# A change to a kernel

A Trainium2 kernel in Tile for eight cores. Each change is traced through the code before it is run; then its result is given, and at the end why.

## The inputs

From the reference program:

~~~python
D_MODEL = 1024
BATCH = 1
SEQ = 256
DEPTH = 2
CHUNK = 64
N_EVEN = (DEPTH + 1) // 2
N_ODD = DEPTH // 2
CONV_DIM = D_MODEL // 2
SHORT_CONV_K = 3
HGRN_WIDTH = D_MODEL // 2
HGRN_HEAD_DIM = 128
HGRN_HEADS = HGRN_WIDTH // HGRN_HEAD_DIM
IN_SPLITS = [CONV_DIM, 2 * CONV_DIM, 3 * CONV_DIM,
             3 * CONV_DIM + HGRN_WIDTH, 3 * CONV_DIM + 2 * HGRN_WIDTH,
             3 * CONV_DIM + 3 * HGRN_WIDTH]
IN_PROJ_DIM = 3 * CONV_DIM + 4 * HGRN_WIDTH
CONF_K = 31
D_FF = 2816
N_EXPERTS = 8
TOP_K = 2
D_FF_EXPERT = 3584
EPS = 1e-6
kernel_name = "hybrid_shortconv_hgrn2_conformer_moe"
_drawn_inputs = setup_float32
def setup_float32(seed: int = 0) -> dict:
    key = jax.random.key(0)
    ks = jax.random.split(key, 32)
    D = D_MODEL
    nrm = lambda k, shape, fan_in: jax.random.normal(k, shape, jnp.float32) * (fan_in ** -0.5)
    gain = lambda k, shape: 1.0 + 0.02 * jax.random.normal(k, shape, jnp.float32)
    small = lambda k, shape: 0.01 * jax.random.normal(k, shape, jnp.float32)
    return {
        'x': jax.random.normal(ks[0], (BATCH, SEQ, D), jnp.float32),
        'ev_norm_mix': gain(ks[1], (N_EVEN, D)),
        'ev_w_in': nrm(ks[2], (N_EVEN, D, IN_PROJ_DIM), D),
        'ev_conv_w': nrm(ks[3], (N_EVEN, SHORT_CONV_K, CONV_DIM), SHORT_CONV_K),
        'hgrn_lower_bounds': 0.1 * jax.random.normal(ks[4], (DEPTH + 1, HGRN_WIDTH), jnp.float32),
        'ev_gnorm': gain(ks[5], (N_EVEN, HGRN_HEAD_DIM)),
        'ev_w_out': nrm(ks[6], (N_EVEN, D, D), D),
        'ev_norm_ffn': gain(ks[7], (N_EVEN, D)),
        'ev_ffn_w1': nrm(ks[8], (N_EVEN, D, D_FF), D),
        'ev_ffn_w3': nrm(ks[9], (N_EVEN, D, D_FF), D),
        'ev_ffn_w2': nrm(ks[10], (N_EVEN, D_FF, D), D_FF),
        'od_norm_mix': gain(ks[11], (N_ODD, D)),
        'od_w_pw1': nrm(ks[12], (N_ODD, D, 2 * D), D),
        'od_b_pw1': small(ks[13], (N_ODD, 2 * D)),
        'od_w_dw': nrm(ks[14], (N_ODD, CONF_K, D), CONF_K),
        'od_b_dw': small(ks[15], (N_ODD, D)),
        'od_ln_g': gain(ks[16], (N_ODD, D)),
        'od_ln_b': small(ks[17], (N_ODD, D)),
        'od_w_pw2': nrm(ks[18], (N_ODD, D, D), D),
        'od_b_pw2': small(ks[19], (N_ODD, D)),
        'od_norm_ffn': gain(ks[20], (N_ODD, D)),
        'od_router': nrm(ks[21], (N_ODD, D, N_EXPERTS), D),
        'od_moe_w1': nrm(ks[22], (N_ODD, N_EXPERTS, D, D_FF_EXPERT), D),
        'od_moe_w3': nrm(ks[23], (N_ODD, N_EXPERTS, D, D_FF_EXPERT), D),
        'od_moe_w2': nrm(ks[24], (N_ODD, N_EXPERTS, D_FF_EXPERT, D), D_FF_EXPERT),
        'final_norm': gain(ks[25], (D,)),
    }
def setup_float32(seed=0):
    import zlib
    import numpy as np
    out = dict(_drawn_inputs(seed))
    spreads = {}
    factors = {'ev_norm_ffn': 2.796,
     'od_b_pw1': 26.824,
     'od_b_dw': 3.247,
     'od_ln_b': 38.491,
     'od_b_pw2': 5.549,
     'od_norm_ffn': 2.941,
     'final_norm': 22.2,
     'od_ln_g': 2.863,
     'ev_gnorm': 2.939}
    for name, (base, spread) in spreads.items():
        noise = np.random.default_rng([zlib.crc32(name.encode()), seed]).standard_normal(out[name].shape)
        drawn = base * np.exp(spread * noise) if base else spread * noise
        out[name] = __import__('jax').numpy.asarray(drawn.astype(out[name].dtype))
    for name, factor in factors.items():
        out[name] = (out[name] * factor).astype(out[name].dtype)
    return out
def setup_inputs():
    return {k: jnp.asarray(v).astype(jnp.bfloat16) for k, v in setup_float32(0).items()}
~~~

## The kernel

This version passes the check below.

~~~python
from concourse import mybir
import concourse.bass as bass
S8 = ("core_a", "core_b", "hbm")
F32 = mybir.dt.float32
F16 = mybir.dt.float16
BF16 = mybir.dt.bfloat16
I32 = mybir.dt.int32
AF = mybir.ActivationFunctionType
OP = mybir.AluOpType
EPS = 1e-6
def input_shard_spec():
    return {
        "ev_w_out": (None, None, S8),
        "ev_ffn_w1": (None, None, S8),
        "ev_ffn_w3": (None, None, S8),
        "ev_ffn_w2": (None, S8, None),
        "od_moe_w1": (None, S8, None, None),
        "od_moe_w3": (None, S8, None, None),
        "od_moe_w2": (None, S8, None, None),
    }
def kernel(tc, ins, outs):
    nc = tc.nc
    G = [list(range(8))]
    V, A, P, T, SP = nc.vector, nc.scalar, nc.gpsimd, nc.tensor, nc.sync
    pid = nc.partition_id()
    head = pid // 2
    G0, G1, G2, G3, G4 = 1, 1, 1, 8, 9
    def mm(out, lhsT, rhs, start, stop, **kw):
        return T.matmul(out, lhsT=lhsT, rhs=rhs, start=start, stop=stop, **kw)
    with (
        tc.sbuf_pool(name="sb", bufs=1) as sb,
        tc.psum_pool(name="ps", bufs=8) as pp,
    ):
        class Region:
            def __init__(self, base, size):
                self.base, self.size, self.cur = base, size, 0
            def at(self, off, size):
                return Region(self.base + off, size)
            def __call__(self, shape, dt, name):
                n = 1
                for d in shape[1:]:
                    n *= d
                n = (n * mybir.dt.size(dt) + 31) // 32 * 32
                assert self.cur + n <= self.size, (name, self.cur, n, self.size)
                t = sb.tile(list(shape), dt, name=name, offset=self.base + self.cur)
                self.cur += n
                return t
        HT = 3584
        rA = Region(0, 32 * HT)
        rB = Region(32 * HT, 57344)
        rH = Region(172032, 16384)
        rK = Region(188416, 212800 - 188416)
        rS1 = rA.at(16 * HT, 16 * HT)
        rF, rC = rA.at(28 * HT, 2 * HT), rA.at(30 * HT, 2 * HT)
        rX = rH.at(0, 16384)
        q0, q1, q2, q3 = (rB.at(14336 * i, 14336) for i in range(4))
        home = {}
        for reg, names in (
            (q0, "w13 wo xo"), (q1, "w2f pw1 Yg"), (q2, "dg Pf uT"), (q3, "H1 sqh Pr up cv Cg"),
            (rF, "zz0 zz1 st ss pr"), (rC, "Rh Rht zc sc_ tc_"),
            (rK, "wr wrb yT h1s h1o h2s H2 nbg iota ltri"),
            (rH, "pw2"), (rX, "xt onesf maskf"),
        ):
            for n in names.split():
                home[n] = reg
        cur = [rS1]
        def AL(shape, dt, name):
            return home.get(name, cur[0])(shape, dt, name)
        def bank(name, dt=F32):
            return pp.tile([128, 512 if dt == F32 else 1024], dt, tag="b", name=name)
        xt = AL([128, 2, 1024], BF16, "xt")
        for t in range(2):
            SP.dma_start(out=xt[:, t, :], in_=ins["x"][0, 128 * t:128 * t + 128, :])
        Vg = rX([128, 128], BF16, "Vg")
        V.memset(Vg[:], 0.0)
        A.dma_start(out=Vg[0:8, :], in_=ins["ev_norm_mix"][0].rearrange("(k p) -> k p", p=128))
        A.preload_act_table_set("natural_log_exp_and_others")
        identf = rK([128, 128], F32, "identf")
        P.memset(identf[:], 1.0)
        P.affine_select(out=identf[:], in_=identf[:], pattern=[[1, 128]], compare_op=OP.is_equal, fill=0.0, base=0, channel_multiplier=-1)
        identb = rK([128, 128], BF16, "identb")
        V.tensor_copy(identb[:], identf[:])
        ident16 = rK([128, 128], F16, "ident16")
        V.tensor_copy(ident16[:], identf[:])
        ones = rK([128, 128], BF16, "ones")
        V.memset(ones[:], 1.0)
        onesm = rK([128, 128], BF16, "onesm")
        V.memset(onesm[:], 1.0 / 1024)
        onesf = AL([128, 256], F32, "onesf")
        V.memset(onesf[:], 1.0)
        epst = rK([128, 1], F32, "epst")
        V.memset(epst[:], EPS)
        maskf = AL([128, 384], F32, "maskf")
        P.memset(maskf[:], 1.0)
        for c0, n, in ((0, 256), (256, 128)):
            P.affine_select(out=maskf[:, c0:c0 + n], in_=maskf[:, c0:c0 + n], pattern=[[1, n]], compare_op=OP.is_ge, fill=0.0, base=0, channel_multiplier=-1)
        warmb = bank("warmb")
        def warm(n, after):
            with tc.issue_after(after.ins):
                for _ in range(n):
                    mm(warmb[:].rearrange("p (a b) -> p a b", a=4), ones[:], ones[:].unsqueeze(1).broadcast_to([128, 4, 128]), True, True)
        def rstd(out, ss, n, tmp):
            A.activation(tmp, ss, AF.Ln, bias=epst[0:tmp.shape[0], :], scale=1.0 / n)
            return A.activation(out, tmp, AF.Exp, scale=-0.5)
        def sigm(out, z, tmp, scale=1.0, negbias=0.0):
            A.activation(tmp, z, AF.Exp, scale=-scale, bias=negbias)
            A.activation(tmp, tmp, AF.Ln, bias=1.0)
            A.activation(out, tmp, AF.Exp, scale=-1.0)
        for _ in range(6):
            mm(warmb[:].rearrange("p (a b) -> p a b", a=4), ones[:], ones[:].unsqueeze(1).broadcast_to([128, 4, 128]), True, True)
        Vr = rX([128, 128], BF16, "Vr")
        V.memset(Vr[:], 0.0)
        A.dma_start(out=Vr[98:101, :], in_=ins["hgrn_lower_bounds"][:, bass.ds(head * 128, 128)])
        A.dma_start(out=Vr[101:102, 64:128], in_=ins["ev_gnorm"][:, bass.ds((pid % 2) * 64, 64)])
        A.dma_start(out=Vr[102:105, 0:64], in_=ins["ev_conv_w"][0, :, bass.ds(pid * 64, 64)])
        Vq = rX([128, 128], BF16, "Vq")
        V.memset(Vq[:], 0.0)
        for i, n in enumerate(["ev_norm_ffn", "od_norm_mix", "od_ln_g", "od_ln_b", "od_b_pw2", "od_norm_ffn"]):
            P.dma_start(out=Vq[8 * i + 8:8 * i + 16, :], in_=ins[n][0].rearrange("(k p) -> k p", p=128))
        P.dma_start(out=Vq[56:64, :], in_=ins["final_norm"][:].rearrange("(k p) -> k p", p=128))
        P.dma_start(out=Vq[64:95, :], in_=ins["od_w_dw"][0, :, bass.ds(pid * 128, 128)])
        P.dma_start(out=Vq[95:96, :], in_=ins["od_b_dw"][:, bass.ds(pid * 128, 128)])
        P.dma_start(out=Vq[96:97, :], in_=ins["od_b_pw1"][:, bass.ds(pid * 128, 128)])
        P.dma_start(out=Vq[97:98, :], in_=ins["od_b_pw1"][:, bass.ds(pid * 128 + 1024, 128)])
        win = ins["ev_w_in"][0]
        def wload(t, off, n):
            SP.dma_start(out=t, in_=win[:, bass.ds(off, n)].rearrange("(k p) n -> p k n", p=128))
        wf = AL([128, 8, 128], BF16, "wf")
        wload(wf[:], head * 128 + 2048, 128)
        wq = AL([128, 8, 128], BF16, "wq")
        wload(wq[:], head * 128 + 1536, 128)
        wi = AL([128, 8, 128], BF16, "wi")
        wload(wi[:, :, 0:64], pid * 64 + 2624 - (pid % 2) * 128, 64)
        wload(wi[:, :, 64:128], pid * 64 + 2560, 64)
        wac = AL([128, 8, 128], BF16, "wac")
        wload(wac[:, :, 0:64], pid * 64, 64)
        wload(wac[:, :, 64:128], pid * 64 + 1024, 64)
        wbg = AL([128, 8, 128], BF16, "wbg")
        wload(wbg[:, :, 0:64], pid * 64 + 512, 64)
        wload(wbg[:, :, 64:128], pid * 64 + 3072, 64)
        bulk = []
        gates = []
        def bload(out, in_):
            d = SP.dma_start(out=out, in_=in_)
            sync = mybir.DependencyInfo(mybir.DependencyClass.Sync, mybir.DependencyReason.DATA)
            if bulk:
                tc.add_manual_dep(d.ins, bulk[-1].ins.name, mybir.DependencyInfo(mybir.DependencyClass.NoSync, mybir.DependencyReason.DATA), reason="bulk order")
            if len(bulk) >= 3:
                tc.add_manual_dep(d.ins, bulk[-3].ins.name, sync, reason="bulk window")
            while gates:
                tc.add_manual_dep(d.ins, gates.pop().ins.name, sync, reason="bulk gate")
            bulk.append(d)
        wo = AL([128, 8, 128], BF16, "wo")
        for h in range(2):
            bload(wo[64 * h:64 * h + 64], ins["ev_w_out"][0, 512 * h:512 * h + 512, :].rearrange("(r p) n -> p r n", p=64))
        w13 = AL([128, 8, 2, 352], BF16, "w13")
        for j, n in enumerate(["ev_ffn_w1", "ev_ffn_w3"]):
            bload(w13[:, :, j, :], ins[n][0].rearrange("(k p) n -> p k n", p=128))
        w2f = AL([128, 3, 1024], BF16, "w2f")
        bload(w2f[:, 0:2, :], ins["ev_ffn_w2"][0, 0:256, :].rearrange("(k p) n -> p k n", p=128))
        bload(w2f[0:96, 2, :], ins["ev_ffn_w2"][0, 256:352, :])
        W13 = {}
        W2 = [None] * 28
        w2t = {}
        def wpiece(q, w, kp):
            t = rA.at((8 * q + 4 * w + kp) * HT, HT)([128, 2, 896], BF16, f"wm{q}{w}{kp}")
            src = ins["od_moe_w3" if w else "od_moe_w1"][0, 0]
            bload(t[:], src[256 * kp:256 * kp + 256, 896 * q:896 * q + 896].rearrange("(k p) n -> p k n", p=128))
            for k in range(2):
                W13[q, w, 2 * kp + k] = t[:, k, :]
        def w2piece(q, a):
            if a == 0:
                w2t[q] = rB.at(14336 * q, 14336)([128, 7, 1024], BF16, f"wm2{q}")
            n = 1 if a > 3 and q == 3 else min(2, 7 - a)
            f = 7 * q + a
            bload(w2t[q][:, a:a + n, :], ins["od_moe_w2"][0, 0][128 * f:128 * f + 128 * n, :].rearrange("(k p) n -> p k n", p=128))
            for c in range(n):
                W2[f + c] = w2t[q][:, a + c, :]
        todo = []
        for kind, q in (("13", 0), ("13", 1), ("2", 0), ("13", 2), ("2", 1), ("13", 3), ("2", 2), ("2", 3)):
            if kind == "13":
                todo += [(wpiece, (q, w, kp)) for w in range(2) for kp in range(4)]
            else:
                todo += [(w2piece, (q, a)) for a in ((0, 2, 4, 5, 6) if q == 3 else (0, 2, 4, 6))]
        def wpieces(n):
            for _ in range(n):
                fn, args = todo.pop(0)
                fn(*args)
        wpieces(1)
        xg = AL([128, 8, 256], F16, "xg")
        pv = bank("pv", BF16)
        T.transpose(pv[:, 0:128], Vg[:], identb[:])
        gm = rK([128, 8], F32, "gm")
        x_ = V.tensor_copy(gm[:], pv[:, 0:8])
        dgx = [AL([128, 128], F32, f"dgx{t}") for t in range(2)]
        junk = AL([128, 1024], BF16, "junk")
        sx = rK([128, 2], F32, "sx")
        for t in range(2):
            A.activation(junk[:], xt[:, t, :], AF.Square, accum_out=sx[:, t:t + 1])
        rx = rK([128, 2], F32, "rx")
        rstd(rx[:], sx[:], 1024, sx[:])
        for kb in range(2):
            pt = bank("pt", BF16)
            for kk in range(4):
                for t in range(2):
                    T.transpose(pt[:, kk * 256 + t * 128:kk * 256 + t * 128 + 128], xt[:, t, (kb * 4 + kk) * 128:(kb * 4 + kk) * 128 + 128], identb[:])
            for kk in range(4):
                k = kb * 4 + kk
                if k == 6:
                    for t in range(2):
                        with tc.issue_after(x_.ins):
                            x_ = V.tensor_scalar_mul(dgx[t][:], identf[:], rx[:, t:t + 1])
                with tc.issue_after(x_.ins):
                    x_ = V.tensor_scalar_mul(xg[:, k, :], pt[:, kk * 256:kk * 256 + 256], gm[:, k:k + 1])
        pv = bank("pv", BF16)
        T.transpose(pv[:, 0:128], Vr[:], identb[:])
        VS = rK([128, 128], F32, "VS")
        xo = AL([128, 2, 128], BF16, "xo")
        def proj(w, name):
            p = bank(name)
            for k in range(8):
                mm(p[:, 0:256], w[:, k, :], xg[:, k, :], k == 0, k == 7)
            return p
        pR = bank("pR")
        pf = bank("pf")
        for k in range(4):
            mm(pf[:, 0:256], wf[:, k, :], xg[:, k, :], k == 0, False)
        for t in range(2):
            mm(pR[:, 128 * t:128 * t + 128], onesf[:, 0:128], dgx[t][:], True, True)
        for k in range(4, 8):
            mm(pf[:, 0:256], wf[:, k, :], xg[:, k, :], False, k == 7)
        Rb_ = AL([128, 256], F32, "Rb_")
        A.activation(Rb_[:], pR[:, 0:256], AF.Copy)
        Rb = Rb_[:]
        psc = bank("psc")
        with tc.issue_after(x_.ins):
            v_ = V.tensor_copy(VS[:], pv[:, 0:128])
        R2 = AL([128, 256], F32, "R2")
        P.tensor_tensor(out=R2[0:64, :], in0=Rb[0:64, :], in1=Rb[0:64, :], op=OP.mult)
        lbm = rK([128, 1], F32, "lbm")
        V.tensor_tensor(out=lbm[:], in0=VS[:, 98:99], in1=VS[:, 99:100], op=OP.max)
        V.tensor_tensor(out=lbm[:], in0=lbm[:], in1=VS[:, 100:101], op=OP.max)
        lbe = rK([128, 3], F32, "lbe")
        lbe_ = V.tensor_scalar(out=lbe[:], in0=VS[:, 98:101], scalar1=lbm[:], scalar2=None, op0=OP.subtract)
        lbs = rK([128, 1], F32, "lbs")
        A.activation(lbe[:], lbe[:], AF.Exp, accum_out=lbs[:])
        V.reciprocal(lbs[:], lbs[:])
        lb = rK([128, 1], F32, "lb")
        V.tensor_tensor(out=lb[:], in0=lbe[:, 0:1], in1=lbs[:], op=OP.mult)
        oml = rK([128, 1], F32, "oml")
        V.tensor_scalar(out=oml[:], in0=lb[:], scalar1=-1.0, scalar2=1.0, op0=OP.mult, op1=OP.add)
        noml = rK([128, 1], F32, "noml")
        noml_ = V.tensor_scalar(out=noml[:], in0=lb[:], scalar1=1.0, scalar2=None, op0=OP.subtract)
        pq = proj(wq, "pq")
        pvv = bank("pvv")
        for t in range(2):
            for k in range(8):
                mm(pvv[:, t * 128:t * 128 + 128], xg[:, k, t * 128:t * 128 + 128], wi[:, k, :], k == 0, k == 7)
        iota = AL([128, 256], F16, "iota")
        P.iota(iota[:], pattern=[[1, 256]], base=0, channel_multiplier=0, allow_small_or_imprecise_dtypes=True)
        onec = rK([128, 1], F32, "onec")
        P.memset(onec[:], 1.0)
        ltri = AL([128, 128], F32, "ltri")
        P.memset(ltri[:], 1.0)
        P.affine_select(out=ltri[:], in_=ltri[:], pattern=[[1, 128]], compare_op=OP.is_gt, fill=0.0, base=0, channel_multiplier=-1)
        pac = proj(wac, "pac")
        pbg = proj(wbg, "pbg")
        def et(name, shape=(128, 256), dt=F32):
            return AL(shape, dt, name)
        zf = et("zf")
        with tc.issue_after(lbe_.ins):
            zf_ = V.tensor_tensor(out=zf[:], in0=pf[:, 0:256], in1=Rb, op=OP.mult)
        with tc.issue_after(zf_.ins), tc.issue_after(noml_.ins):
            V.memset(psc[64:128, 0:384], 0.0)
            V.tensor_copy(xo[:], xt[:, :, bass.ds(pid * 128, 128)])
        tf = et("tf")
        sg = et("sg")
        sigm(sg[:], zf[:], tf[:])
        lf = et("lf")
        A.activation(lf[:], sg[:], AF.Ln, scale=oml[:], bias=lb[:])
        bb = et("bb")
        V.tensor_tensor_scan(bb[:], onesf[:], lf[:], 0.0, op0=OP.mult, op1=OP.add)
        kk_ = et("kk_")
        V.tensor_scalar(out=kk_[:], in0=sg[:], scalar1=noml[:], scalar2=oml[:], op0=OP.mult, op1=OP.add)
        bb4 = bb[:].rearrange("p (c l) -> p c l", l=64)
        nanc = et("nanc", (128, 4))
        V.tensor_scalar_mul(nanc[:].unsqueeze(2), bb4[:, :, 31:32], -1.0)
        D1 = et("D1", (128, 4, 64))
        V.tensor_tensor(out=D1[:], in0=bb4, in1=bb4[:, :, 31:32].broadcast_to([128, 4, 64]), op=OP.subtract)
        E2 = et("E2")
        A.activation(E2[:], D1[:].rearrange("p c l -> p (c l)"), AF.Exp, scale=-1.0)
        qn = et("qn")
        V.tensor_tensor(out=qn[:], in0=pq[:, 0:256], in1=Rb, op=OP.mult)
        kt = et("kt")
        V.tensor_tensor(out=kt[:], in0=kk_[:], in1=E2[:], op=OP.mult)
        Eq = et("Eq", (128, 4, 256))
        qs = et("qs", (128, 4, 256))
        for c in range(4):
            eq_ = A.activation(Eq[:, c, 64 * c:], bb[:, 64 * c:], AF.Exp, bias=nanc[:, c:c + 1])
            q_ = V.tensor_tensor(out=qs[:, c, 64 * c:], in0=qn[:, 64 * c:], in1=Eq[:, c, 64 * c:], op=OP.mult)
        vs = et("vs", (128, 2, 128))
        with tc.issue_after(eq_.ins):
            for t in range(2):
                A.activation(vs[:, t, :], pvv[:, t * 128:t * 128 + 128], AF.Copy, scale=rx[:, t:t + 1])
        with tc.issue_after(q_.ins):
            zbg = et("zbg")
            z_ = V.tensor_tensor(out=zbg[:], in0=pbg[:, 0:256], in1=Rb, op=OP.mult)
        for c in range(4):
            t, h = c // 2, c % 2
            n = 256 - 64 * c
            c1 = 256 * (t + 1) - 128 * t
            mm(psc[64 * h:64 * h + 64, c1 - n:c1], kt[:, 64 * c:64 * c + 64], qs[:, c, 64 * c:], True, True)
        sm = et("sm", (128, 384))
        with tc.issue_after(z_.ins):
            sm_ = V.tensor_tensor(out=sm[:], in0=psc[:, 0:384], in1=maskf[:], op=OP.mult)
        yT = et("yT", dt=F16)
        with tc.issue_after(sm_.ins):
            sgg = et("sgg")
            gt_ = et("gt_")
            sigm(sgg[64:128, :], zbg[64:128, :], gt_[64:128, :])
            ax2 = et("ax2")
            V.tensor_tensor(out=ax2[0:64, :], in0=pac[0:64, 0:256], in1=R2[0:64, :], op=OP.mult)
            cx = et("cx", (128, 258))
            V.memset(cx[0:64, 0:2], 0.0)
            V.tensor_tensor(out=cx[0:64, 2:258], in0=ax2[0:64, :], in1=pac[64:128, 0:256], op=OP.mult)
            cva = et("cva")
            cvb = et("cvb")
            cv_ = A.activation(cva[0:64, :], cx[0:64, 2:258], AF.Copy, scale=VS[0:64, 104:105])
            V.scalar_tensor_tensor(out=cvb[0:64, :], in0=cx[0:64, 1:257], scalar=VS[0:64, 103:104], in1=cva[0:64, :], op0=OP.mult, op1=OP.add)
            V.scalar_tensor_tensor(out=cva[0:64, :], in0=cx[0:64, 0:256], scalar=VS[0:64, 102:103], in1=cvb[0:64, :], op0=OP.mult, op1=OP.add)
            wg = et("wg")
            V.scalar_tensor_tensor(out=wg[64:128, :], in0=zbg[64:128, :], scalar=VS[64:128, 101:102], in1=sgg[64:128, :], op0=OP.mult, op1=OP.mult)
            V.tensor_tensor(out=yT[0:64, :], in0=cva[0:64, :], in1=zbg[0:64, :], op=OP.mult)
        po = bank("po")
        mm(po[:, 0:256], vs[:, 0, :], sm[:, 0:256], True, False, skip_group_check=True)
        mm(po[:, 128:256], vs[:, 1, :], sm[:, 256:384], False, True, skip_group_check=True)
        osq = et("osq", dt=BF16)
        with tc.issue_after(cv_.ins):
            A.activation(osq[:], po[:, 0:256], AF.Square)
        pso = bank("pso")
        last_po = T.matmul(pso[:, 0:256], lhsT=ones[:], rhs=osq[:], start=True, stop=True)
        pv2 = bank("pv2", BF16)
        T.transpose(pv2[:, 0:128], Vq[:], identb[:])
        VT = rK([128, 128], F32, "VT")
        Ro = et("Ro")
        Rot = et("Rot")
        ro_ = rstd(Ro[:], pso[:, 0:256], 128, Rot[:])
        with tc.issue_after(ro_.ins):
            A.activation(VT[:], pv2[:, 0:128], AF.Copy)
        orn = et("orn")
        V.tensor_tensor(out=orn[64:128, :], in0=po[64:128, 0:256], in1=wg[64:128, :], op=OP.mult)
        last_y = V.tensor_tensor(out=yT[64:128, :], in0=orn[64:128, :], in1=Ro[64:128, :], op=OP.mult)
        def allgather(dst, src, pat="R p f -> S p R f", sizes=None):
            with tc.collective(replica_groups=G, shared_outs=[dst], sems=1) as cc:
                inc = cc.remote_dma_broadcast_einops(dst, src, remote_sem=cc.sems[0], repeat=pat, sizes=sizes)
                cc.wait_inc(cc.sems[0], inc, acquire=[dst])
        def alltoall(dst, src):
            with tc.collective(replica_groups=G, shared_outs=[dst], sems=1) as cc:
                inc = cc.remote_dma_broadcast_einops(dst, src, remote_sem=cc.sems[0], rearrange="R p S c -> S p R c")
                cc.wait_inc(cc.sems[0], inc, acquire=[dst])
        def halves(dst, src, **pat):
            with tc.collective(replica_groups=G, shared_outs=dst, sems=2) as cc:
                inc = [cc.remote_dma_broadcast_einops(dst[h], src[h], remote_sem=cc.sems[h], **pat) for h in range(2)]
                for h in range(2):
                    cc.wait_inc(cc.sems[h], inc[h], acquire=[dst[h]])
        GATHER = dict(repeat="R p f -> S p R f")
        SCATTER = dict(rearrange="R p S c -> S p R c")
        cur[0] = None
        Yg = AL([128, 2, 8, 128], F16, "Yg")
        halves([Yg[:, 0], Yg[:, 1]], [yT[:, 0:128], yT[:, 128:256]], **GATHER)
        with tc.issue_after(last_y.ins), tc.issue_after(ro_.ins):
            for k in range(8):
                wv = w13[:, k].rearrange("p j n -> p (j n)")
                if k < 5:
                    V.tensor_scalar_mul(wv.bitcast(F16), wv, VT[:, 8 + k:9 + k])
                else:
                    A.activation(wv.bitcast(F16), wv, AF.Copy, scale=VT[:, 8 + k:9 + k])
        warm(8, last_po)
        gates.append(last_y)
        wpieces(G0)
        h1s = et("h1s", dt=F16)
        h1o = et("h1o")
        for h in range(2):
            ph = bank("ph")
            mm(ph[:, 0:128], xo[:, h, :], identb[:], True, False)
            for r in range(8):
                i_ = mm(ph[:, 0:128], wo[:, r, :], Yg[:, h, r, :], False, r == 7)
            c_ = V.tensor_copy(h1s[:, 128 * h:128 * h + 128], ph[:, 0:128])
            A.activation(h1o[:, 128 * h:128 * h + 128], ph[:, 0:128], AF.Copy)
        warm(6, i_)
        gates.append(c_)
        dg = AL([128, 31, 128], BF16, "dg")
        def diag(j0, j1, after):
            with tc.issue_after(after.ins):
                V.tensor_tensor(out=dg[:, j0:j1, :], in0=identb[:].unsqueeze(1).broadcast_to([128, j1 - j0, 128]), in1=VT[:, 64 + j0:64 + j1].unsqueeze(2).broadcast_to([128, j1 - j0, 128]), op=OP.mult)
        pw1 = AL([128, 8, 2, 128], BF16, "pw1")
        for j in range(2):
            bload(pw1[:, :, j, :], ins["od_w_pw1"][0, :, bass.ds(pid * 128 + 1024 * j, 128)].rearrange("(k p) n -> p k n", p=128))
        wrb = AL([128, 8, 8], BF16, "wrb")
        bload(wrb[:], ins["od_router"][0].rearrange("(k p) n -> p k n", p=128))
        pw2 = AL([128, 8, 1024], BF16, "pw2")
        for h in range(4):
            bload(pw2[:, 2 * h:2 * h + 2, :], ins["od_w_pw2"][0, 256 * h:256 * h + 256, :].rearrange("(k p) n -> p k n", p=128))
        wpieces(G1)
        wr = AL([128, 8, 8], F32, "wr")
        nbg = AL([128, 1], F32, "nbg")
        with tc.issue_after(c_.ins):
            V.tensor_scalar_mul(nbg[:], VT[:, 97:98], -1.0)
        diag(7, 13, c_)
        sqh = AL([128, 2, 8, 128], BF16, "sqh")
        Rh, Rht = et("Rh"), et("Rht")
        def stats(H):
            p = bank("pst")
            for h in range(2):
                A.activation(sqh[:, h, 0:4, :], H[:, h, 0:4, :], AF.Square)
                V.tensor_tensor(out=sqh[:, h, 4:8, :], in0=H[:, h, 4:8, :], in1=H[:, h, 4:8, :], op=OP.mult)
                V.tensor_tensor(out=sqh[:, h, 0:4, :], in0=sqh[:, h, 0:4, :], in1=sqh[:, h, 4:8, :], op=OP.add)
                V.tensor_tensor(out=sqh[:, h, 0:2, :], in0=sqh[:, h, 0:2, :], in1=sqh[:, h, 2:4, :], op=OP.add)
                for k in range(2):
                    i_ = mm(p[:, 128 * h:128 * h + 128], ones[:], sqh[:, h, k, :], k == 0, k == 1)
            rstd(Rh[:], p[:, 0:256], 1024, Rht[:])
            return i_
        H1 = AL([128, 2, 8, 128], F16, "H1")
        halves([H1[:, 0], H1[:, 1]], [h1s[:, 0:128], h1s[:, 128:256]], **GATHER)
        uT = AL([128, 3, 256], F16, "uT")
        MT = [(0, 128), (128, 128), (256, 96)]
        zzs = [AL([128, 2, 256], F32, f"zz{i}") for i in range(2)]
        st, ss, pr = et("st"), et("ss"), et("pr")
        for mi, (m0, ms) in enumerate(MT):
            pz = bank("pz")
            for h, j in ((0, 0), (0, 1), (1, 0), (1, 1)) if mi == 0 else ((0, 0), (0, 1)):
                for k in range(8):
                    w_ = w13[:, k, j, m0:m0 + ms].bitcast(F16)
                    if mi == 0:
                        mm(pz[0:ms, j * 256 + h * 128:j * 256 + h * 128 + 128], w_, H1[:, h, k, :], k == 0, k == 7)
                    else:
                        mm(pz[0:ms, j * 256:j * 256 + 256].rearrange("p (h t) -> p h t", h=2), w_, H1[:, :, k, :], k == 0, k == 7)
            if mi == 0:
                stats(H1)
            zz = zzs[mi % 2]
            V.tensor_tensor(out=zz[0:ms], in0=pz[0:ms, :].rearrange("p (j t) -> p j t", j=2), in1=Rh[0:ms, :].unsqueeze(1).broadcast_to([ms, 2, 256]), op=OP.mult)
            sigm(ss[0:ms, :], zz[0:ms, 0, :], st[0:ms, :])
            V.tensor_tensor(out=pr[0:ms, :], in0=zz[0:ms, 0, :], in1=zz[0:ms, 1, :], op=OP.mult)
            V.tensor_tensor(out=uT[0:ms, mi, :], in0=pr[0:ms, :], in1=ss[0:ms, :], op=OP.mult)
        Pf = AL([128, 2, 8, 128], F16, "Pf")
        pp2 = [bank(f"pp2{j}") for j in range(4)]
        for mi, (m0, ms) in enumerate(MT):
            for c0, cn in ((0, 256),) if mi < 2 else ((0, 128), (128, 128)):
                for D in range(8):
                    o_ = (D % 2) * 256 + c0
                    i_ = mm(pp2[D // 2][:, o_:o_ + cn], w2f[0:ms, mi, D * 128:D * 128 + 128], uT[0:ms, mi, c0:c0 + cn], mi == 0 and D % 2 == 0, mi == 2, skip_group_check=True)
        warm(6, i_)
        for h in range(2):
            for j in range(4):
                o_ = Pf[:, h, 2 * j:2 * j + 2, :]
                i_ = pp2[j][:].rearrange("p (d h t) -> p d h t", d=2, h=2)[:, :, h, :]
                if j % 2 == 0:
                    c_ = V.tensor_copy(o_, i_)
                else:
                    a_ = A.activation(o_, i_, AF.Copy)
        gates.append(a_)
        wpieces(G2)
        diag(13, 23, c_)
        with tc.issue_after(a_.ins):
            for k in range(8):
                wv = pw1[:, k].rearrange("p j n -> p (j n)")
                A.activation(wv.bitcast(F16), wv, AF.Copy, scale=VT[:, 16 + k:17 + k])
        Pr = AL([128, 2, 8, 128], F16, "Pr")
        halves([Pr[:, 0], Pr[:, 1]], [Pf[:, 0], Pf[:, 1]], **SCATTER)
        h2s = et("h2s", dt=F16)
        for h in range(2):
            ph2 = bank("ph2")
            for r in range(8):
                i_ = mm(ph2[:, 0:128], ident16[:], Pr[:, h, r, :], r == 0, r == 7)
            c_ = V.tensor_tensor(out=h2s[:, 128 * h:128 * h + 128], in0=ph2[:, 0:128], in1=h1o[:, 128 * h:128 * h + 128], op=OP.add)
        warm(6, i_)
        gates.append(c_)
        wpieces(G3)
        diag(23, 31, c_)
        H2off = rK.cur
        H2 = AL([128, 2, 8, 128], F16, "H2")
        halves([H2[:, 0], H2[:, 1]], [h2s[:, 0:128], h2s[:, 128:256]], **GATHER)
        pz = bank("pzc")
        for h in range(2):
            for j in (1, 0):
                for k in range(8):
                    i_ = mm(pz[:, j * 256 + h * 128:j * 256 + h * 128 + 128], pw1[:, k, j, :].bitcast(F16), H2[:, h, k, :], k == 0, k == 7)
        stats(H2)
        warm(12, i_)
        zc = et("zc", (128, 2, 256))
        for j in (1, 0):
            V.tensor_tensor(out=zc[:, j, :], in0=pz[:, j * 256:j * 256 + 256], in1=Rh[:], op=OP.mult)
        sc_ = et("sc_")
        tc_ = et("tc_")
        sigm(sc_[:], zc[:, 1, :], tc_[:], negbias=nbg[:])
        up = et("up", (128, 286), F16)
        V.memset(up[:, 0:30], 0.0)
        V.scalar_tensor_tensor(out=up[:, 30:286], in0=zc[:, 0, :], scalar=VT[:, 96:97], in1=sc_[:], op0=OP.add, op1=OP.mult)
        pcv = bank("pcv")
        ND = 7
        for j in range(ND, 31):
            i_ = mm(pcv[:, 0:256], dg[:, j, :], up[:, j:j + 256], j == ND, j == 30)
        cacc = [Rh, Rht]
        V.tensor_scalar(out=cacc[0][:], in0=up[:, 0:256], scalar1=VT[:, 64:65], scalar2=VT[:, 95:96], op0=OP.mult, op1=OP.add)
        for j in range(1, ND):
            V.scalar_tensor_tensor(out=cacc[j % 2][:], in0=up[:, j:j + 256], scalar=VT[:, 64 + j:65 + j], in1=cacc[(j - 1) % 2][:], op0=OP.mult, op1=OP.add)
        warm(5, i_)
        cv = et("cv", dt=F16)
        c_ = V.tensor_tensor(out=cv[:], in0=pcv[:, 0:256], in1=cacc[(ND - 1) % 2][:], op=OP.add)
        Cg = AL([128, 8, 32], F16, "Cg")
        alltoall(Cg[:], cv[:].rearrange("p (s c) -> p s c", s=8))
        gates.append(c_)
        wpieces(G4)
        h2b = rK([128, 8, 32], F32, "h2b")
        V.tensor_tensor(out=h2b[:], in0=H2[:, bass.ds(pid // 4, 1), :, bass.ds((pid % 4) * 32, 32)].rearrange("p a k t -> p (a k) t"), in1=VT[:, 40:48].unsqueeze(2).broadcast_to([128, 8, 32]), op=OP.add)
        h3 = rK([128, 8, 32], F32, "h3")
        Xs = rK([32, 1032], BF16, "Xs")
        Xtoff = rK.cur
        Xt = rK([128, 2, 1032], BF16, "Xt")
        cur[0] = rK.at(rK.cur, rK.size - rK.cur)
        last_mm = [None]
        def colsum(src, name, w=ones):
            p = bank(name)
            for k in range(8):
                last_mm[0] = mm(p[:, 0:32], w[:], src[:, k, :], k == 0, k == 7)
            return p
        def b8(ap):
            return ap.unsqueeze(1).broadcast_to([128, 8, 32])
        def b32(ap):
            return ap.unsqueeze(2).broadcast_to([128, 8, 32])
        pmu = colsum(Cg, "pmu", onesm)
        Tmp0 = rK.cur + cur[0].cur
        xc = et("xc", (128, 8, 32))
        xc_ = V.tensor_tensor(out=xc[:], in0=Cg[:], in1=b8(pmu[:, 0:32]), op=OP.subtract)
        with tc.issue_after(xc_.ins):
            V.tensor_copy(wr[:], wrb[:])
        sqc = et("sqc", (128, 8, 32), BF16)
        A.activation(sqc[:], xc[:], AF.Square)
        pvr = colsum(sqc, "pvr")
        warm(7, last_mm[0])
        Rl = et("Rl", (128, 32))
        Rlt = et("Rlt", (128, 32))
        rstd(Rl[:], pvr[:, 0:32], 1024, Rlt[:])
        zn = et("zn", (128, 8, 32))
        V.tensor_tensor(out=zn[:], in0=xc[:], in1=b32(VT[:, 24:32]), op=OP.mult)
        V.tensor_tensor(out=zn[:], in0=zn[:], in1=b8(Rl[:]), op=OP.mult)
        V.tensor_tensor(out=zn[:], in0=zn[:], in1=b32(VT[:, 32:40]), op=OP.add)
        sl = et("sl", (128, 8, 32))
        sigm(sl[:], zn[:], xc[:])
        zl = et("zl", (128, 8, 32), F16)
        V.tensor_tensor(out=zl[:], in0=zn[:], in1=sl[:], op=OP.mult)
        pp3 = bank("pp3")
        for m in range(8):
            for r in range(8):
                i_ = mm(pp3[:, m * 32:m * 32 + 32], pw2[:, r, m * 128:m * 128 + 128], zl[:, r, :], r == 0, r == 7)
        warm(4, i_)
        V.tensor_tensor(out=h3[:].rearrange("p m t -> p (m t)"), in0=pp3[:, 0:256], in1=h2b[:].rearrange("p m t -> p (m t)"), op=OP.add)
        A.activation(sqc[:], h3[:], AF.Square)
        hg = xc
        V.tensor_tensor(out=hg[:], in0=h3[:], in1=b32(VT[:, 48:56]), op=OP.mult)
        def tokstat(sq, name):
            p = bank("p" + name)
            for k in range(8):
                mm(p[0:32, 0:1], sq[:, k, :], ones[:, 0:1], k == 0, k == 7)
            r, rt = et("r" + name, (32, 1)), et("rt" + name, (32, 1))
            rstd(r[:], p[0:32, 0:1], 1024, rt[:])
            return r
        r3 = tokstat(sqc, "r3")
        pl = bank("pl")
        for k in range(8):
            i_ = mm(pl[0:32, 0:8], hg[:, k, :], wr[:, k, :], k == 0, k == 7)
        hg16 = et("hg16", (128, 8, 32), F16)
        A.activation(hg16[:], hg[:], AF.Copy)
        pTx = [bank("pTx", F16) for _ in range(2)]
        with tc.issue_after(i_.ins):
            for m in range(8):
                t_ = T.transpose(pTx[m // 4][0:32, (m % 4) * 128:(m % 4) * 128 + 128], hg16[:, m, :], ident16[:])
        lg = et("lg", (32, 8))
        V.tensor_scalar_mul(lg[:], pl[0:32, 0:8], r3[:])
        m8 = et("m8", (32, 8))
        V.max(out=m8[:], in_=lg[:])
        le = et("le", (32, 8))
        l_ = V.tensor_scalar(out=le[:], in0=lg[:], scalar1=m8[:, 0:1], scalar2=None, op0=OP.subtract)
        with tc.issue_after(l_.ins):
            V.tensor_scalar_mul(Xs[:, 0:512], pTx[0][0:32, 0:512], r3[:])
        e_ = A.activation(le[:], le[:], AF.Exp)
        with tc.issue_after(e_.ins):
            a_ = A.activation(Xs[:, 512:1024], pTx[1][0:32, 0:512], AF.Copy, scale=r3[:])
        gs = et("gs", (32, 8))
        gsum = et("gsum", (32, 1))
        V.scalar_tensor_tensor(out=gs[:], in0=lg[:], scalar=m8[:, 1:2], in1=le[:], op0=OP.is_ge, op1=OP.mult, accum_out=gsum[:])
        V.reciprocal(gsum[:], gsum[:])
        g_ = V.tensor_scalar_mul(Xs[:, 1024:1032].bitcast(F16), gs[:], gsum[:])
        pzt = [bank(f"pzm{i}") for i in range(3)]
        acc = [bank(f"acc{j}") for j in range(4)]
        with tc.issue_after(g_.ins):
            for b in pzt + acc[:1]:
                V.memset(b[:], 0.0)
        with tc.issue_after(a_.ins):
            A.preload_act_table_set("silu_and_others")
            for b in acc[1:]:
                A.activation(b[:].rearrange("p (a b) -> p a b", a=4), ones[:].unsqueeze(1).broadcast_to([128, 4, 128]), AF.Copy, scale=0.0)
        warm(19, t_)
        gates.append(a_)
        wpieces(len(todo))
        allgather(Xt[:], Xs[:], "R (p t) c -> S (R p) t c", sizes={"p": 16, "t": 2})
        h3h = rH.at(14336, 2048)([128, 256], F16, "h3h")
        with tc.issue_after(g_.ins):
            V.tensor_copy(h3h[:], h3[:].rearrange("p m t -> p (m t)"))
        cur[0] = rK.at(Tmp0, 5632)
        gate = et("gate", (128, 2))
        V.tensor_copy(gate[:].unsqueeze(2), Xt[:, :, 1024:1032].bitcast(F16)[:, :, bass.ds(pid, 1)])
        sel = et("sel", (128, 2))
        s2 = et("s2", (128, 1))
        V.tensor_scalar(out=sel[:], in0=gate[:], scalar1=0.0, scalar2=0.0, op0=OP.is_gt, op1=OP.add, accum_out=s2[:])
        pn = pzt[2]
        mm(pn[:, 0:1], ltri[:], s2[:], True, True)
        mm(pn[0:1, 2:3], onec[:], s2[:], True, True)
        cnt = et("cnt", (1, 4), I32)
        big = et("big", (1, 3))
        d_ = V.tensor_scalar(out=cnt[:, 0:1], in0=pn[0:1, 2:3], scalar1=1.0, scalar2=None, op0=OP.max)
        reg = T.value_load(cnt[0:1, 0:1], min_val=1, max_val=256)
        msh = T.move_shape([T.shape_register(0)], [[(1, reg)]])
        def dyn(ap, i=0):
            return ap.shape_from_register(T.shape_register(i))
        pos = et("pos", (128, 2))
        V.tensor_copy(pos[:, 0:1], pn[:, 0:1])
        V.tensor_tensor(out=pos[:, 1:2], in0=pn[:, 0:1], in1=sel[:, 0:1], op=OP.add)
        Pm = AL([128, 2, 256], BF16, "Pm")
        Pg = AL([128, 2, 256], BF16, "Pg")
        for t in range(2):
            d_ = V.tensor_scalar(out=Pm[:, t, :], in0=iota[:], scalar1=pos[:, t:t + 1], scalar2=sel[:, t:t + 1], op0=OP.is_equal, op1=OP.mult)
        with tc.issue_after(d_.ins):
            for i, w in enumerate((512.0, 256.0, 128.0)):
                V.tensor_scalar(out=big[:, i:i + 1], in0=pn[0:1, 2:3], scalar1=128.5, scalar2=w, op0=OP.is_gt, op1=OP.mult)
            V.tensor_scalar(out=cnt[:, 1:4], in0=big[:], scalar1=1.0, scalar2=None, op0=OP.max)
        XeT = rK.at(H2off, 4096)([128, 8, 256], BF16, "XeT")
        with tc.issue_after(msh.ins):
            for j in range(4):
                for kk in range(2):
                    k = 2 * j + kk
                    for t in range(2):
                        mm(dyn(acc[j][:, kk * 256:kk * 256 + 256]), Xt[:, t, k * 128:k * 128 + 128], dyn(Pm[:, t, :]), t == 0, t == 1)
                o_ = XeT[:, 2 * j:2 * j + 2, :].rearrange("p k n -> p (k n)")
                if j % 2 == 0:
                    V.tensor_copy(o_, acc[j][:])
                else:
                    A.activation(o_, acc[j][:], AF.Copy)
        for t in range(2):
            V.tensor_scalar(out=Pg[:, t, :], in0=iota[:], scalar1=pos[:, t:t + 1], scalar2=gate[:, t:t + 1], op0=OP.is_equal, op1=OP.mult)
        rH2 = rH.at(0, 14336)
        hT = rH2([128, 28, 256], BF16, "hT")
        sl1 = [AL([128, 256], BF16, f"sl1{i}") for i in range(2)]
        PgT = AL([128, 2, 128, 2], BF16, "PgT")
        def gather_back():
            for j in range(2):
                pgt = acc[2 + j][:, 0:128].bitcast(BF16)
                for t in range(2):
                    T.transpose(pgt[:, t * 128:t * 128 + 128], Pg[:, t, j * 128:j * 128 + 128], identb[:])
                V.tensor_copy(PgT[:, j].rearrange("p q t -> p t q"), pgt[:, 0:256].rearrange("p (t q) -> p t q", t=2))
        with tc.issue_after(msh.ins):
            last_a, msh2, msh3 = [None], [], []
            def up_f(f):
                if f == 4:
                    gather_back()
                    for i in (1, 2, 3):
                        r_ = T.value_load(cnt[0:1, i:i + 1], min_val=1, max_val=512)
                        msh2.append(T.move_shape([T.shape_register(i)], [[(1, r_)]]))
                    for e in (V, A):
                        r_ = e.value_load(cnt[0:1, 1:2], min_val=1, max_val=512)
                        msh3.append(e.move_shape([e.shape_register(0)], [[(1, r_)]]))
                pz = pzt[f % 3]
                q, fo = f // 7, (f % 7) * 128
                for j in range(2):
                    for k in range(8):
                        mm(dyn(pz[:, j * 256:j * 256 + 256]), W13[q, j, k][:, fo:fo + 128], dyn(XeT[:, k, :]), k == 0, k == 7)
                last_a[0] = A.activation(sl1[f % 2][:], pz[:, 0:256], AF.Silu)
                v_ = V.tensor_tensor(out=hT[:, f, :], in0=sl1[f % 2][:], in1=pz[:, 256:512], op=OP.mult)
            def down_w(f):
                for m in range(8):
                    mm(dyn(acc[m // 2][:, (m % 2) * 256:(m % 2) * 256 + 256]), W2[f][:, m * 128:m * 128 + 128], dyn(hT[:, f, :]), f == 0 and m % 2 == 0, f == 20, skip_group_check=True)
            def down_t(f):
                ws = [W2[f][:, 512 * h:512 * h + 512] for h in range(2)]
                with tc.issue_after(msh2[2].ins):
                    for h in range(2):
                        mm(dyn(tsb[h][:], 1), hT[:, f, 128:256], dyn(ws[h], 1), f == 21, f == 27, skip_group_check=True)
                for h in range(2):
                    mm(tsa[h][:], hT[:, f, 0:128], ws[h], f == 21, f == 27, skip_group_check=True)
            for f in range(14):
                up_f(f)
            for f in range(7):
                down_w(f)
            for f in range(14, 21):
                up_f(f)
            for f in range(7, 14):
                down_w(f)
            for f in range(21, 28):
                up_f(f)
            for f in range(14, 21):
                down_w(f)
            yE = rK.at(H2off, 4096)([128, 8, 256], BF16, "yE")
            for j in range(4):
                o_ = yE[:, 2 * j:2 * j + 2, :].rearrange("p m n -> p (m n)")
                if j % 2 == 0:
                    V.tensor_copy(o_, acc[j][:])
                else:
                    A.activation(o_, acc[j][:], AF.Copy)
            tsa, tsb = pzt[0:2], [pzt[2], warmb]
            for f in range(21, 23):
                down_t(f)
            for m in range(8):
                h, c0 = m // 4, (m % 4) * 128
                with tc.issue_after(msh2[2].ins):
                    mm(dyn(tsb[h][:, c0:c0 + 128], 3), yE[:, m, 128:256], dyn(identb[:], 3), False, False, skip_group_check=True)
                mm(tsa[h][:, c0:c0 + 128], yE[:, m, 0:128], identb[:], False, False, skip_group_check=True)
            for f in range(23, 28):
                down_t(f)
        a_ = last_a[0]
        yt = rA.at(0, 2 * HT)([128, 2, 1024], BF16, "yt")
        Ys = [rA.at((2 + i) * HT, HT)([128, 8, 4, 32], BF16, f"Ys{i}") for i in range(2)]
        with tc.issue_after(a_.ins):
            A.preload_act_table_set("natural_log_exp_and_others")
        P.memset(yt[:, 1, :], 0.0)
        for i, e in enumerate((V, A)):
            o_, i_ = (t.shape_from_register(e.shape_register(0)) for t in (yt[:, 1, 512 * i:512 * i + 512], tsb[i][:]))
            with tc.issue_after(msh3[i].ins):
                if i == 0:
                    V.tensor_copy(o_, i_)
                else:
                    A.activation(o_, i_, AF.Copy)
        for i in range(2):
            V.tensor_copy(yt[:, 0, 256 * i:256 * i + 256], tsa[0][:, 256 * i:256 * i + 256])
            A.activation(yt[:, 0, 512 + 256 * i:768 + 256 * i], tsa[1][:, 256 * i:256 * i + 256], AF.Copy)
        PgTf = PgT[:].rearrange("p j q t -> p j (q t)")
        for jj in range(4):
            pys = bank("pys")
            for j in range(2):
                for mm_ in range(2):
                    m = 2 * jj + mm_
                    o_, r_ = pys[:, mm_ * 256:mm_ * 256 + 256], PgTf[:, j]
                    if j:
                        with tc.issue_after(msh2[2].ins):
                            i_ = mm(dyn(o_, 2), yt[:, j, m * 128:m * 128 + 128], dyn(r_, 2), False, True, skip_group_check=True)
                    else:
                        mm(o_, yt[:, j, m * 128:m * 128 + 128], r_, mm_ == 0, False, skip_group_check=True)
            p_ = pys[:].rearrange("p (m s t) -> p s m t", m=2, s=8)
            o_ = Ys[jj // 2][:, :, 2 * (jj % 2):2 * (jj % 2) + 2, :]
            if jj % 2 == 0:
                V.tensor_copy(o_, p_)
            else:
                A.activation(o_, p_, AF.Copy)
        warm(6, i_)
        Yr = [rA.at((4 + i) * HT, HT)([128, 8, 128], BF16, f"Yr{i}") for i in range(2)]
        with tc.collective(replica_groups=G, shared_outs=[Yr[0][:], Yr[1][:]], sems=2) as cc:
            inc = [cc.remote_dma_broadcast_einops(Yr[i][:], Ys[i][:].rearrange("p s m t -> p s (m t)"), remote_sem=cc.sems[i], rearrange="R p S c -> S p R c") for i in range(2)]
            for i in range(2):
                cc.wait_inc(cc.sems[i], inc[i], acquire=[Yr[i][:]])
        cur[0] = rA.at(6 * HT, 4 * HT)
        pfin = [bank(f"pfin{i}") for i in range(2)]
        sqf = et("sqf", (128, 8, 32), BF16)
        hf16 = et("hf16", (128, 8, 32), F16)
        for i in range(2):
            mm(pfin[i][:, 0:128], ident16[:], h3h[:, 128 * i:128 * i + 128], True, False)
            for r in range(8):
                mm(pfin[i][:, 0:128], identb[:], Yr[i][:, r, :], False, r == 7)
            hf = pfin[i][:, 0:128].rearrange("p (m t) -> p m t", m=4)
            A.activation(sqf[:, 4 * i:4 * i + 4], hf, AF.Square)
            V.tensor_tensor(out=hf16[:, 4 * i:4 * i + 4], in0=hf, in1=VT[:, 56 + 4 * i:60 + 4 * i].unsqueeze(2).broadcast_to([128, 4, 32]), op=OP.mult)
        pT = [bank("pT", F16) for _ in range(2)]
        rf = tokstat(sqf, "rf")
        for m in range(8):
            T.transpose(pT[m // 4][0:32, (m % 4) * 128:(m % 4) * 128 + 128], hf16[:, m, :], ident16[:])
        ot = AL([32, 4, 256], BF16, "ot")
        for i in range(2):
            V.tensor_scalar_mul(ot[:, 2 * i, :], pT[i][0:32, 0:256], rf[:])
            A.activation(ot[:, 2 * i + 1, :], pT[i][0:32, 256:512], AF.Copy, scale=rf[:])
        og = rA.at(10 * HT, 6 * HT)([32, 4, 8, 256], BF16, "og")
        with tc.collective(replica_groups=G, shared_outs=[og[:, j] for j in range(4)], sems=4) as cc:
            inc = [cc.remote_dma_broadcast_einops(og[:, j], ot[:, j, :], remote_sem=cc.sems[j], repeat="R p f -> S p R f") for j in range(4)]
            for j in range(4):
                cc.wait_inc(cc.sems[j], inc[j], acquire=[og[:, j]])
        for j in range(4):
            SP.dma_start(out=outs[0][0].rearrange("(r p) n -> p r n", p=32)[:, :, 256 * j:256 * j + 256], in_=og[:, j])
~~~

## The check

Each version is built for the chip and then run in the instruction-level simulator with its race detector on. The run must end, and the outputs must be finite and agree with the reference within bounds. A version can fail by a data race, a semaphore race, a deadlock, NaN or inf, wrong values, a read of memory that it has not written, or a refusal by the build. The simulator fills memory that was never written with NaN and refuses most reads of bytes that still belong to an earlier tile. Tile gives a tile its slot at its first write; tiles of one tag take their slots in the order in which the code first writes them, while other ready work may be reordered; a deadlock over slots is found when the kernel is built.

## Change 1, to the kernel above

~~~diff
--- before.py
+++ after.py
@@ -151,8 +151,9 @@
                 tc.add_manual_dep(d.ins, gates.pop().ins.name, sync, reason="bulk gate")
             bulk.append(d)
         wo = AL([128, 8, 128], BF16, "wo")
-        for h in range(2):
-            bload(wo[64 * h:64 * h + 64], ins["ev_w_out"][0, 512 * h:512 * h + 512, :].rearrange("(r p) n -> p r n", p=64))
+        bload(wo[:].rearrange("p b n -> p (b n)").rearrange("(r h a) c -> r h a c", h=2, a=8), ins["ev_w_out"][0].rearrange("(h r a b) n -> r h a (b n)", h=2, r=8, a=8))
+        wr8 = rF.at(0, 2048)([8, 1024], BF16, "wr8")
+        bload(wr8[:], ins["od_router"][0].rearrange("(k p) n -> k (p n)", p=128))
         w13 = AL([128, 8, 2, 352], BF16, "w13")
         for j, n in enumerate(["ev_ffn_w1", "ev_ffn_w3"]):
             bload(w13[:, :, j, :], ins[n][0].rearrange("(k p) n -> p k n", p=128))
@@ -367,7 +368,7 @@
         SCATTER = dict(rearrange="R p S c -> S p R c")
         cur[0] = None
         Yg = AL([128, 2, 8, 128], F16, "Yg")
-        halves([Yg[:, 0], Yg[:, 1]], [yT[:, 0:128], yT[:, 128:256]], **GATHER)
+        halves([Yg[:, 0], Yg[:, 1]], [yT[:, 0:128], yT[:, 128:256]], repeat="R (q b) t -> S (R q) b t", sizes=dict(q=16, b=8))
         with tc.issue_after(last_y.ins), tc.issue_after(ro_.ins):
             for k in range(8):
                 wv = w13[:, k].rearrange("p j n -> p (j n)")
@@ -375,7 +376,12 @@
                     V.tensor_scalar_mul(wv.bitcast(F16), wv, VT[:, 8 + k:9 + k])
                 else:
                     A.activation(wv.bitcast(F16), wv, AF.Copy, scale=VT[:, 8 + k:9 + k])
-        warm(8, last_po)
+        pwr = bank("pwr", BF16)
+        with tc.issue_after(last_po.ins):
+            for n in range(8):
+                i_ = T.transpose(pwr[:, 8 * n:8 * n + 8], wr8[:].rearrange("k (p n) -> k n p", n=8)[:, n, :], identb[0:8, 0:8])
+        wr = AL([128, 8, 8], F32, "wr")
+        warm(8, i_)
         gates.append(last_y)
         wpieces(G0)
         h1s = et("h1s", dt=F16)
@@ -396,16 +402,14 @@
         pw1 = AL([128, 8, 2, 128], BF16, "pw1")
         for j in range(2):
             bload(pw1[:, :, j, :], ins["od_w_pw1"][0, :, bass.ds(pid * 128 + 1024 * j, 128)].rearrange("(k p) n -> p k n", p=128))
-        wrb = AL([128, 8, 8], BF16, "wrb")
-        bload(wrb[:], ins["od_router"][0].rearrange("(k p) n -> p k n", p=128))
         pw2 = AL([128, 8, 1024], BF16, "pw2")
         for h in range(4):
             bload(pw2[:, 2 * h:2 * h + 2, :], ins["od_w_pw2"][0, 256 * h:256 * h + 256, :].rearrange("(k p) n -> p k n", p=128))
         wpieces(G1)
-        wr = AL([128, 8, 8], F32, "wr")
         nbg = AL([128, 1], F32, "nbg")
         with tc.issue_after(c_.ins):
             V.tensor_scalar_mul(nbg[:], VT[:, 97:98], -1.0)
+            V.tensor_copy(wr[:].rearrange("p k n -> p n k"), pwr[:, 0:64].rearrange("p (n k) -> p n k", n=8))
         diag(7, 13, c_)
         sqh = AL([128, 2, 8, 128], BF16, "sqh")
         Rh, Rht = et("Rh"), et("Rht")
@@ -532,8 +536,6 @@
         Tmp0 = rK.cur + cur[0].cur
         xc = et("xc", (128, 8, 32))
         xc_ = V.tensor_tensor(out=xc[:], in0=Cg[:], in1=b8(pmu[:, 0:32]), op=OP.subtract)
-        with tc.issue_after(xc_.ins):
-            V.tensor_copy(wr[:], wrb[:])
         sqc = et("sqc", (128, 8, 32), BF16)
         A.activation(sqc[:], xc[:], AF.Square)
         pvr = colsum(sqc, "pvr")
~~~

### Trace

1. Hunks in order.
 - Hunk 1: `wo` is loaded by one DMA with a four-dimensional SBUF view instead of two. A new tile `wr8` [8,1024] BF16 sits at `rF.at(0, 2048)` and is loaded second on the bulk chain.
 - Hunk 2: the first gather writes `Yg` under "R (q b) t -> S (R q) b t", q=16, b=8.
 - Hunk 3: a new PSUM tile `pwr` (tag "b") takes eight transposes of `wr8`, issued after `last_po`; `wr` is allocated here.
 - Hunk 4: `wrb` and its load go; `wr` is filled by a copy from `pwr` after `c_`.
 - Hunk 5: the old copy into `wr` goes.

2. Does the new contraction order pair up? `Yg[16R+q, h, b, t]` holds row 8q+b of core R's `yT`. With q = 8h'+a that row is 64h'+8a+b, which is channel 512h'+64R+8a+b of the concatenated 1024. The new `wo[16r+8h'+a, b, n]` holds row 512h'+64r+8a+b of `ev_w_out` under "(h r a b) n". At R=0, q=0, b=0 both give row 0. At R=3, q=9, b=2 the gather gives row 74 of core 3, global 512+192+8+2=714, and `wo` partition 57, b=2 gives the same. At R=7, q=15, b=7 both give 1023. The loop `wo[:, r, :], Yg[:, h, r, :]` now runs over b, eight trips, so the sum is unchanged.

3. Is the four-dimensional destination of `wo` addressable? `"(r h a) c -> r h a c"` steps 16, 8 and 1 partitions in its first three dims. The Trainium skill's DMA page warns that an SBUF-side pattern whose non-leading dims step whole partitions mis-addresses. Those three destination dims are, however, jointly one dense run of 128 partitions and could be folded into a single partition dim before the DMA is formed. The printed lines do not show whether that folding occurs. This stays an open risk, to be weighed last.

4. Are the transposes legal and is their layout right? `wr8[k, p*8+n]` is router row 128k+p, column n. Viewed as "k n p" at n, the input is [8,128] with step 8, and the output is [128,8] into `pwr[:, 8n:8n+8]`. Operand and identity are BF16, and `identb[0:8, 0:8]` is [8,8]. The PSUM page says that a 2-byte transpose writes in pairs; each output is unit-step, even in length and starts at byte 16n, a multiple of 4, so each element lands at its place. A transpose clears only has_written bits in its bank, and nothing accumulates in `pwr`. The copy reads `pwr` as (n k) and writes `wr` as "p n k", so `wr[p,k,n]` is right. V may read PSUM.

5. Who else owns the bytes of `wr8`? `rF = rA.at(28 * HT, 2 * HT)` while `rS1 = rA.at(16 * HT, 16 * HT)`, so `rF` begins at 12*3584 = 43008 inside `rS1`. `wr8` covers 43008 to 45056 of `rS1`. Until `cur[0] = None`, every unhomed `AL` and `et` tile is bumped through `rS1`. In the passing code the `rF` names `zz0 zz1 st ss pr` are first written only in the FFN, after the mixer. `wr8` is written at the start, so the sum must be done.

6. The bump pointer in bytes. `wf wq wi wac wbg` 5*2048 = 10240. `xg` 4096 → 14336. `dgx0 dgx1` 1024 → 15360. `junk` 2048 → 17408. `Rb_`, `R2` → 19456. `zf tf sg lf bb kk_` 6*1024 → 25600. `nanc` 32 → 25632. `D1 E2 qn kt` 4096 → 29728. `Eq` 4096 → 33824. `qs` 4096 → 37920. `vs` → 38944. `zbg` → 39968. `sm` 1536 → 41504. `yT` F16 512 → 42016. `sgg` 42016 to 43040. `gt_` 43040 to 44064. `ax2` 44064 to 45088. `cx` starts at 45088. The names `xt onesf maskf iota ltri xo wo w13` are homed elsewhere and do not count.

7. So `wr8` overlaps the last 32 bytes of `sgg`, all of `gt_`, and the first 992 bytes of `ax2`. None of the three is in `home`. Which tile takes the bytes first? The `wr8` load is traced near the start, before `w13` and `wpieces(1)`. Its only bulk edge is a NoSync one to the single `wo` load, as `bulk` has one entry then, and `gates` is empty. It is ready at once, whereas `sgg`, `gt_` and `ax2` need `pbg` or `pac`, and so the whole projection. `wr8` therefore holds the bytes first.

8. When does `wr8` let go? A tile is released after all its accessors, and its only readers are the eight transposes under `with tc.issue_after(last_po.ins):`. `last_po` is the matmul that reads `osq`. `osq` is written under `with tc.issue_after(cv_.ins):`, and both are on A. `cv_` is `A.activation(cva[0:64, :], cx[0:64, 2:258], AF.Copy, ...)`, which reads `cx`. `cx` columns 2 to 257 come from `V.tensor_tensor(out=cx[0:64, 2:258], in0=ax2[0:64, :], ...)`, and `ax2` must first be written.

9. The write of `ax2` needs the bytes 44064 to 45056 that `wr8` still holds. The cycle is: `ax2` waits for the release of `wr8`; the release waits for the transposes; those wait for `last_po`; `last_po` waits for `osq`; `osq` is ordered behind `cv_`; `cv_` reads `cx`; `cx` reads `ax2`.

10. Could partition ranges break the cycle? `wr8` has 8 partitions and `ax2` is written on partitions 0 to 63, so partitions 0 to 7 meet. The language also reserves a tile's bytes on all 128 partitions. Could `ax2` go ahead before `wr8` is loaded? Only if the scheduler held back a ready early DMA until the middle of the mixer. The later bulk loads are chained NoSync behind it too, and no line asks for such a delay.

11. A second, separate loop through `gt_`: `sigm(sgg[64:128, :], zbg[64:128, :], gt_[64:128, :])` also waits for those bytes, and `wg` and `last_y` follow from `sgg`. This adds nothing to the verdict, since `ax2` alone closes the cycle.

12. Remaining places. `pwr` holds one of eight tag-"b" slots until the copy after `c_`, so `ph` and `warmb` still have room. `wr` in `rK` is now taken before `h1s`, and `wrb`'s 128 bytes are gone, so `rK` does not grow. The router matmul reads `wr` long after the copy. None of these adds a fault.

13. Ranking. The slot cycle of steps 8 and 9 is found when the kernel is built and does not depend on data. The mis-addressing risk of step 3 would show only in a run, or as a refusal of the operand, and rests on unseen lowering. The forecast is a deadlock over `wr8`'s bytes, with `ax2` the waiting tile.

Verdict before the run: it deadlocks (chance of passing: 6 in 100).

### Result

The version deadlocked.

~~~text
concourse.bass_interp.DeadlockException: Deadlock detected!
Tile gt__360 (needed by I-361, InstActivation from kernel.py::106) is waiting for a slot of tag 'offset=99872 bytes=1024 bufs=1 align_bytes=32' of pool 'sb' (bufs=1); live tiles on the bytes of that tag's free slots: wr8_173.
Tile ax2_364 (needed by I-365, InstTensorTensor from kernel.py::323) is waiting for a slot of tag 'offset=100896 bytes=1024 bufs=1 align_bytes=32' of pool 'sb' (bufs=1); live tiles on the bytes of that tag's free slots: wr8_173.
Tile cx_366 (needed by I-367, InstMemset from kernel.py::325) is waiting for a slot of tag 'offset=101920 bytes=1056 bufs=1 align_bytes=32' of pool 'sb' (bufs=1); live tiles on the bytes of that tag's free slots: wr8_173.
If tiles on the same bytes must be live at the same time, give one of them other bytes, for example with offset= or a larger ring window.
Core 0, ins I-362, InstActivation from kernel.py::107 deadlocked waiting for instruction I-361, InstActivation from kernel.py::106 to complete in instruction I-362
Core 0, ins I-363, InstActivation from kernel.py::108 deadlocked waiting for instruction I-362, InstActivation from kernel.py::107 to complete in instruction I-363
Core 0, ins I-368, InstTensorTensor from kernel.py::326 deadlocked waiting for instruction I-365, InstTensorTensor from kernel.py::323 to complete in instruction I-368
Core 0, ins I-371, InstActivation from kernel.py::329 deadlocked waiting for instruction I-368, InstTensorTensor from kernel.py::326 to complete in instruction I-371
Core 0, ins I-372, InstTensorScalarPtr from kernel.py::330 deadlocked waiting for instruction I-368, InstTensorTensor from kernel.py::326 to complete in instruction I-372
Core 0, ins I-372, InstTensorScalarPtr from kernel.py::330 deadlocked waiting for instruction I-367, InstMemset from kernel.py::325 to complete in instruction I-372
[cut]
~~~

## Trying a fix

Steps 8 and 9 found it: `ax2_364` waits at 100896 for `wr8_173` (100352 to 102400), through I-365, I-368 and I-371. `yT` lies in `rK`, so step 6 ran 512 bytes high: `gt__360` (99872) and `cx_366` (101920) overlap, `sgg` does not. Mixer tiles end at 109632.

~~~diff
--- before.py
+++ after.py
@@ -153,5 +153,5 @@
         wo = AL([128, 8, 128], BF16, "wo")
         bload(wo[:].rearrange("p b n -> p (b n)").rearrange("(r h a) c -> r h a c", h=2, a=8), ins["ev_w_out"][0].rearrange("(h r a b) n -> r h a (b n)", h=2, r=8, a=8))
-        wr8 = rF.at(0, 2048)([8, 1024], BF16, "wr8")
+        wr8 = rC.at(5120, 2048)([8, 1024], BF16, "wr8")
         bload(wr8[:], ins["od_router"][0].rearrange("(k p) n -> k (p n)", p=128))
         w13 = AL([128, 8, 2, 352], BF16, "w13")
~~~

`wr8` moves to 112640 to 114688, beyond `orn`, the last mixer tile, which ends at 109632. Its only later neighbours are `tc_` and the expert piece `wm313`, both first written after the transposes can finish, so no cycle remains. `rC` is exactly filled: 5120 + 2048 = 7168. The risk left is the four-dimensional partition view of `wo`, which the deadlock may have hidden, besides the values of the new router path. Chance of passing: 77 in 100.

The patched version was refused by the build.

~~~text
ValueError: I-172: the build refuses the DMA traced at kernel.py:144. Dim 1 of its destination access pattern on wo_171, [[16384, 8], [8192, 2], [1, 8192]] ([step, count] in elements), steps 8 partitions, but only dim 0's step may select partitions of SB. Step partitions in dim 0 only: reorder the other side of the copy instead, or issue one DMA for each step of dim 1.
~~~

### A second try, on top of the first

The first try's cause held: no slot wait is reported, and the refusal it hid now shows. I-172 is the single `bload(wo[:]...)`, step 3's open risk. A row of `wo` is 8 * 128 = 1024 elements, so r steps 16384 (16 partitions, count 8) and h steps 8192 (8 partitions, count 2), while a and the row merge into 8192. The h step stands in dim 1. Destination order alone is dense, but the source strides are 512 rows for h and 64 for r. A repair must give each DMA one uniform partition dim and keep row 512h+64r+8a+b at partition 16r+8h+a, because the new gather needs it. Fixing r and h leaves eight adjacent partitions from 64 consecutive rows. The router load into `wr8` already steps partitions in dim 0 only.

~~~diff
--- before.py
+++ after.py
@@ -152,5 +152,7 @@
             bulk.append(d)
         wo = AL([128, 8, 128], BF16, "wo")
-        bload(wo[:].rearrange("p b n -> p (b n)").rearrange("(r h a) c -> r h a c", h=2, a=8), ins["ev_w_out"][0].rearrange("(h r a b) n -> r h a (b n)", h=2, r=8, a=8))
+        for r in range(8):
+            for h in range(2):
+                bload(wo[16 * r + 8 * h:16 * r + 8 * h + 8], ins["ev_w_out"][0, 512 * h + 64 * r:512 * h + 64 * r + 64, :].rearrange("(a b) n -> a b n", b=8))
         wr8 = rC.at(5120, 2048)([8, 1024], BF16, "wr8")
         bload(wr8[:], ins["od_router"][0].rearrange("(k p) n -> k (p n)", p=128))
~~~

Sixteen loads of eight partitions cover all 128, each with partitions in dim 0 alone, and the pairing of step 2 is unchanged. The bulk chain grows by fifteen entries whose waits point only backwards, so no cycle arises. The gather's source splits partitions by (q b), as the passing `Xs` gather does by (p t), so it likely builds. The remaining risk is a further refusal there or in the eight transposes. Chance of passing: 82 in 100.

The patched version passed the check.

The pass confirms both repairs together, in the simulator only (the patched version was not run on a chip), and shows that the gather and the transposes build. The patch cures both faults and keeps the new layout and router path; it gives up the single `wo` load for sixteen. "A repair must" keep row 512h+64r+8a+b at partition 16r+8h+a only while the gather stays as printed; changing `repeat=` and `wo` together is another place to mend.

## Why change 1 failed

The messages give two rules. A tile whose bytes a live tile holds waits until that tile is released, so the live tile's readers may not depend on it. In the passing kernel the `rF` bytes were written through `rF` only in the FFN, after the mixer tiles, and the router load went to `wrb` in `rK`.

The second rule is that only dim 0 of the SBUF-side pattern of a plain `dma_start` may select partitions. The build judges the dims left after both sides are matched, so a destination that is dense by itself can still be split, as here. The two old `wo` loads kept the rule: each took one half, and "(r p) n -> p r n" put p alone in the partition dim.

On a chip. The build stops while the instructions are being ordered, so no program exists and nothing reaches a chip.

The trace in hindsight. The forecast was right. Steps 8 and 9 decided it, with the chain through `ax2`, `cx`, `cv_` and `osq`.

Step 6 is false at "`yT` F16 512 → 42016": `home` puts `yT` in `rK`, so `gt_` starts at 42528, `ax2` at 43552 and `cx` at 44576 within `rS1`. Step 7's "last 32 bytes of `sgg`, all of `gt_`, and the first 992 bytes of `ax2`" should be none of `sgg`, the last 544 of `gt_`, all of `ax2`, the first 480 of `cx`. Step 9's "44064 to 45056" should be 43552 to 44576. Step 10's "Only if the scheduler held back a ready early DMA" is false as well: of overlapping tiles placed by offset, Tile keeps the first writes in program order, so `ax2` could not go ahead of `wr8` in any case. Step 11's "second, separate loop" is false: `wg` and `last_y` do not lead to `last_po`.

Step 3's open risk was a real second fault. Its "could be folded into a single partition dim" fails: the build refused the view once the deadlock was gone.

To carry over. When a tile is placed at a fixed offset and loaded early, list every tile that is bumped through the same bytes and first written later in the program, checking each name's home. Then follow what each use of the new tile waits for; if that includes a write of one of them, the build deadlocks. For a `dma_start`, step the SBUF side's partitions in dim 0 only, and do not count on partition dims to fold into one.
